# Second FFN: gate/up block sums moved from accumulating DMA to the vector engine, and the low half of the last plain tile gathered into one buffer

A Trainium2 kernel in raw Bass, reviewed for correctness before it was run.

## The reference

~~~python
import math
import jax, jax.numpy as jnp
from jax import lax
import numpy as np
D_MODEL = 1024
BATCH = 1
SEQ = 512
DEPTH = 1
D_MIX = D_MODEL
D_POOL = D_MIX // 2
POOL_WINDOWS = (2, 4, 8, 16)
N_POOL_GROUPS = len(POOL_WINDOWS)
POOL_GROUP = D_POOL // N_POOL_GROUPS
D_GMLP = D_MIX - D_POOL
N_GMLP_HEADS = 8
GMLP_HEAD = D_GMLP // N_GMLP_HEADS
CHUNK = 128
D_FF = 2816
N_SUB = 3
N_MOD = 3
EPS = 1e-6
HALF_STEP = 0.5
kernel_name = "hybrid_pool_gmlp_macaron_adaln"
def rms_norm(x, g):
    xf = x.astype(jnp.float32)
    r = lax.rsqrt(jnp.mean(xf * xf, axis=-1, keepdims=True) + EPS)
    return (xf * r).astype(x.dtype) * g
def layer_norm(x, g, b):
    xf = x.astype(jnp.float32)
    mu = jnp.mean(xf, axis=-1, keepdims=True)
    var = jnp.mean(jnp.square(xf - mu), axis=-1, keepdims=True)
    return ((xf - mu) * lax.rsqrt(var + EPS)).astype(x.dtype) * g + b
def modulate(h, shift, scale):
    return h * (1.0 + scale[:, None, :]) + shift[:, None, :]
def swiglu(h, w_in, w_out):
    gu = h @ w_in
    g, u = jnp.split(gu, 2, axis=-1)
    return (jax.nn.silu(g) * u) @ w_out
def causal_multiscale_pool(xp, w_pool, pool_scale):
    B, S, _ = xp.shape
    xg = xp.reshape(B, S, N_POOL_GROUPS, POOL_GROUP)
    xf = xg.astype(jnp.float32)
    cs = jnp.cumsum(xf, axis=1)
    pos = jnp.arange(S, dtype=jnp.int32)
    outs = []
    for i, w in enumerate(POOL_WINDOWS):
        c_i = cs[:, :, i]
        c_prev = jnp.pad(c_i[:, :-w], ((0, 0), (w, 0), (0, 0)))
        cnt = jnp.minimum(pos + 1, w).astype(jnp.float32)[None, :, None]
        outs.append((c_i - c_prev) / cnt - xf[:, :, i])
    pooled = jnp.stack(outs, axis=2).astype(xp.dtype)
    mixed = jnp.einsum('bsgc,gcd->bsgd', pooled, w_pool)
    return mixed.reshape(B, S, D_POOL) * pool_scale
def chunked_spatial_gating(zb, ln_g, ln_b, w_spatial, b_spatial):
    B, S, _ = zb.shape
    z = jax.nn.gelu(zb)
    u, v = jnp.split(z, 2, axis=-1)
    v = layer_norm(v, ln_g, ln_b)
    vc = v.reshape(B, S // CHUNK, CHUNK, N_GMLP_HEADS, GMLP_HEAD)
    mask = jnp.tril(jnp.ones((CHUNK, CHUNK), dtype=bool))
    ws = jnp.where(mask[None], w_spatial, jnp.zeros((), w_spatial.dtype))
    sv = jnp.einsum('hts,bnshc->bnthc', ws, vc)
    sv = sv + jnp.transpose(b_spatial)[None, None, :, :, None]
    return u * sv.reshape(B, S, D_GMLP)
def setup_inputs(seed: int = 0) -> dict:
    key = jax.random.key(seed)
    ks = jax.random.split(key, 24)
    f32 = jnp.float32
    L, D = DEPTH, D_MODEL
    def nrm(k, shape, fan_in):
        return jax.random.normal(k, shape, f32) * (fan_in ** -0.5)
    def gain(k, shape):
        return 1.0 + 0.05 * jax.random.normal(k, shape, f32)
    return {
        "x": jax.random.normal(ks[0], (BATCH, SEQ, D), f32),
        "c": jax.random.normal(ks[1], (BATCH, D), f32),
        "w_ada": nrm(ks[2], (L, D, N_SUB * N_MOD * D), D),
        "b_ada": 0.02 * jax.random.normal(ks[3], (L, N_SUB * N_MOD * D), f32),
        "norm_ffn1_g": gain(ks[4], (L, D)),
        "ffn1_w_in": nrm(ks[5], (L, D, 2 * D_FF), D),
        "ffn1_w_out": nrm(ks[6], (L, D_FF, D), D_FF),
        "norm_mix_g": gain(ks[7], (L, D)),
        "w_mix_in": nrm(ks[8], (L, D, D_POOL + 2 * D_GMLP), D),
        "w_pool": nrm(ks[9], (L, N_POOL_GROUPS, POOL_GROUP, POOL_GROUP), POOL_GROUP),
        "pool_scale": gain(ks[10], (L, D_POOL)),
        "gmlp_ln_g": gain(ks[11], (L, D_GMLP)),
        "gmlp_ln_b": 0.02 * jax.random.normal(ks[12], (L, D_GMLP), f32),
        "w_spatial": nrm(ks[13], (L, N_GMLP_HEADS, CHUNK, CHUNK), CHUNK),
        "b_spatial": gain(ks[14], (L, N_GMLP_HEADS, CHUNK)),
        "w_mix_out": nrm(ks[15], (L, D_MIX, D), D_MIX),
        "norm_ffn2_g": gain(ks[16], (L, D)),
        "ffn2_w_in": nrm(ks[17], (L, D, 2 * D_FF), D),
        "ffn2_w_out": nrm(ks[18], (L, D_FF, D), D_FF),
        "norm_final_g": gain(ks[19], (D,)),
    }
def reference(x, c, w_ada, b_ada, norm_ffn1_g, ffn1_w_in, ffn1_w_out,
              norm_mix_g, w_mix_in, w_pool, pool_scale, gmlp_ln_g, gmlp_ln_b,
              w_spatial, b_spatial, w_mix_out, norm_ffn2_g, ffn2_w_in, ffn2_w_out,
              norm_final_g):
    B = x.shape[0]
    c_act = jax.nn.silu(c)
    for l in range(DEPTH):
        mod = (c_act @ w_ada[l] + b_ada[l]).reshape(B, N_SUB, N_MOD, D_MODEL)
        h = modulate(rms_norm(x, norm_ffn1_g[l]), mod[:, 0, 0], mod[:, 0, 1])
        x = x + HALF_STEP * mod[:, 0, 2][:, None, :] * swiglu(h, ffn1_w_in[l], ffn1_w_out[l])
        h = modulate(rms_norm(x, norm_mix_g[l]), mod[:, 1, 0], mod[:, 1, 1])
        proj = h @ w_mix_in[l]
        xa = proj[..., :D_POOL]
        zb = proj[..., D_POOL:]
        ya = causal_multiscale_pool(xa, w_pool[l], pool_scale[l])
        yb = chunked_spatial_gating(zb, gmlp_ln_g[l], gmlp_ln_b[l], w_spatial[l], b_spatial[l])
        mix = jnp.concatenate([ya, yb], axis=-1) @ w_mix_out[l]
        x = x + mod[:, 1, 2][:, None, :] * mix
        h = modulate(rms_norm(x, norm_ffn2_g[l]), mod[:, 2, 0], mod[:, 2, 1])
        x = x + HALF_STEP * mod[:, 2, 2][:, None, :] * swiglu(h, ffn2_w_in[l], ffn2_w_out[l])
    return rms_norm(x, norm_final_g)
_drawn_inputs = setup_inputs
def setup_inputs(seed=0):
    import zlib
    import numpy as np
    out = dict(_drawn_inputs(seed))
    spreads = {}
    factors = {'norm_ffn1_g': 2.728,
     'pool_scale': 2.871,
     'gmlp_ln_g': 4.97,
     'gmlp_ln_b': 27.477,
     'b_spatial': 3.495,
     'norm_ffn2_g': 3.579}
    for name, (base, spread) in spreads.items():
        noise = np.random.default_rng([zlib.crc32(name.encode()), seed]).standard_normal(out[name].shape)
        drawn = base * np.exp(spread * noise) if base else spread * noise
        out[name] = __import__('jax').numpy.asarray(drawn.astype(out[name].dtype))
    for name, factor in factors.items():
        out[name] = (out[name] * factor).astype(out[name].dtype)
    return out
~~~

## The kernel before

This version passed the check below.

Parts that the change does not touch are left out, as marked.

~~~python
from contextlib import ExitStack
import concourse.bass as bass
from concourse import mybir
P = 128
F32 = mybir.dt.float32
F32R = mybir.dt.float32r
ALU = mybir.AluOpType
ACT = mybir.ActivationFunctionType
EPS = 1e-6
HALF_STEP = 0.5
POOL_WINDOWS = (2, 4, 8, 16)
PAD = max(POOL_WINDOWS)
def build_program(nc, x, c, w_ada, b_ada, norm_ffn1_g, ffn1_w_in, ffn1_w_out, norm_mix_g, w_mix_in,
                  w_pool, pool_scale, gmlp_ln_g, gmlp_ln_b, w_spatial, b_spatial, w_mix_out,
                  norm_ffn2_g, ffn2_w_in, ffn2_w_out, norm_final_g, out):
    T, D = x.shape[1], x.shape[2]
    F = ffn1_w_out.shape[1]
    HEADS = w_spatial.shape[1]
    HC = D // 2 // HEADS
    KD, KF, KH = D // P, F // P, D // 2 // P
    NT = T // P
    NMOD = w_ada.shape[2] // P
    TILES = 2 * KD
    FULL = TILES * P
    PLAIN = (6, 2)
    UP1 = 0
    MIXIN = UP1 + PLAIN[0]
    MIXOUT = MIXIN + 2 + KD // 2
    UP2 = MIXOUT + KD // 2
    UP_AT, P_AT = (UP1, UP2), (0, PLAIN[0])
    NORM_OF = (0, 2)
    assert T == 512 and KF % 2 == 0 and D == 1024 and HEADS * HC == D // 2 and HC == 64
    FIRST = 2 * KD
    X_EVEN, X_ODD = (6, 0, 2, 4), (7, 5, 1, 3)
    FIRST_BANK = (7, 5)
    UNIT = 4 * P
    UNITS = (NMOD - FIRST) // 4
    Q = 32
    LINKS = KD + 2
    KA = KD // 2
    NQ = P // Q
    TH = T // 2
    HALVES = (slice(0, TH), slice(TH, T))
    LAST_BANK = (5, 3)
    MIX_LAST = ((2, 3), (5, 6))
    SPREAD = {1: (4, 6), 2: (4, 2)}
    def steps_of(ks, half):
        return [(k, slice(0, T) if half is None else HALVES[half], half) for k in ks]
    STEPS = {0: steps_of(range(KD), None),
             1: steps_of(range(KD // 2), 0) + steps_of(range(KD // 2), 1) + steps_of(range(KD // 2, KD), None),
             2: steps_of(range(KD), 0) + steps_of(range(KD), 1)}
    SCALED = (0, 1, 3, 4)
    HSUM_AT = ((0, HALVES[0]), (0, HALVES[1]), (KD // 2, HALVES[1]), (KD // 2, HALVES[0]))
    HSUMS = (1, 1 + KD // 2, 1 + KD, 1 + KD + KD // 2)
    HALVED = (0, 1, 2, MIXIN + 1)
    GF = KF // 2
    BL = KD // 2 * P
    SW = 7 * BL
    DN = GF * P
    D1_AT = SW - DN
    NS = tuple(KF - p for p in PLAIN)
    N0 = tuple(GF - p for p in PLAIN)
    PIECES = ((0, 2), (2, 5), (5, 7))
    EARLY, EARLY_K = (2, 4), 2 * BL // P
    def up_item(f, n):
        return n + (KD if n >= N0[f] else 0)
    def down_item(f, g, m):
        return N0[f] + m + g * (KD + GF)
    UP_ITEMS = tuple({up_item(f, n) for n in range(NS[f])} for f in range(2))
    def pieces(f, i):
        return sum(3 if j in UP_ITEMS[f] else 1 for j in range(i))
    def landed(f, i):
        return 16 * sum(3 if j in UP_ITEMS[f] else 2 for j in range(i % 2, i + 1, 2))
    def paired(f, i):
        return 32 * sum(1 for j in range(i % 2, i + 1, 2) if j in UP_ITEMS[f])
    def added(f, i):
        return 16 * sum(1 for j in range(i % 2, i + 1, 2) if j in UP_ITEMS[f])
    ADA_PLAIN = {0: (0,), 1: (1, 2), 4: (3,)}
    ADA_IN = ((0, 2, 20, 21, 22, 23), (1, 3))
    HOSTED = ({down_item(0, g, m): 5 + 10 * g + n for g, ms in enumerate(((0, 1, 2, 3, 4, 5, 7), (0, 1, 2, 3, 4)))
               for n, m in enumerate(ms)},
              {down_item(1, 0, m): 24 + m for m in range(4)})
    DRIPS = ((4,), (12, 13, 14))
    TAKES = ((0, 2), (2, 8), (8, 12), (12, 13), (13, 14))
# ... lines 85 to 93 left out
    LONG_LAG = {1: KD * KD, 2: KD + 2}
    H_AT = {0: 0, 1: KD, 2: KD + len(STEPS[1])}
    X_AT = {0: 0, 1: KD - 1, 2: 2 * KD - 3}
    SQ_AT = {0: 0, 1: KD, 2: 2 * KD - 1}
    LAST_AT = {0: 0, 1: 2, 2: 6}
    DONE_AT = {1: 0, 2: 2, 3: 5}
    def square_at(n, m):
        return m % 2 * 2 if n == 1 else 0
    LAST_SQ = {1: (1, 2), 2: (4, 6), 3: (7, 8)}
# ... lines 103 to 107 left out
    NV = at
    ctx = ExitStack()
    with ctx:
        def sb(name, shape, dt=F32, scope=ctx):
            return scope.enter_context(nc.sbuf_tensor(name, shape, dt))
        def sem(name):
            return ctx.enter_context(nc.semaphore(name))
        xT = sb("xT", [P, KD, T])
        with ExitStack() as over_w:
            sw_raw = sb("sw_raw", [P, 2, SW], F32, over_w)
            sw_hi = sb("sw_hi", [P, SW], F32R, over_w)
            sw_lo_b = sb("sw_lo_b", [P, SW - D1_AT], F32R, over_w)
            ev = sb("ev", [P, 9, TH], F32, over_w)
        with ExitStack() as over_w:
            last_hi = sb("last_hi", [P, FULL], F32R, over_w)
            last_lo_b = sb("last_lo_b", [P, KA * P], F32R, over_w)
        ada_raw = sb("ada_raw", [P, 2, KA // 2, UNIT])
        beside_w = sb("beside_w", [P, UNIT])
        w_raw2 = sb("w_raw", [P, 2, FULL])
        w_split = sb("w_split", [P, 2, 2, FULL], F32R)
        w_raw = [w_raw2[:, 0], w_raw2[:, 1]]
        w_hi = [w_split[:, 0, 0], w_split[:, 1, 0]]
        w_lo = [w_split[:, 0, 1], w_split[:, 1, 1]]
        ada_part = sb("ada_part", [P, UNITS, UNIT // Q])
        fold = sb("fold", [P, P])
# ... lines 133 to 140 left out
        small = sb("small", [P, 64])
        with ExitStack() as over_h:
            vrow = sb("vrow", [P, P], F32, over_h)
        with ExitStack() as over_h:
            out_tok = sb("out_tok", [P, NT, D], F32, over_h)
        h_hi = sb("h_hi", [P, KD, T], F32R)
# ... lines 147 to 156 left out
        with ExitStack() as over_a:
            v_raw = sb("v_raw", [P, 2, FULL], F32, over_a)
            v_split = sb("v_split", [P, 2, FULL], F32R, over_a)
        with ExitStack() as over_a:
            y_hi = sb("y_hi", [P, KD, T], F32R, over_a)
            y_lo = sb("y_lo", [P, KD, T], F32R, over_a)
# ... lines 163 to 171 left out
            ws_raw = sb("ws_raw", [P, HEADS, P], F32, over_a)
            wsT = sb("wsT", [P, HEADS, P], F32, over_a)
        with ExitStack() as over_a:
            before_more = sb("before_more", [P, 8 * KA * TH + 2 * GF * T], F32, over_a)
            more_raw = sb("more_raw", [P, 2, KA // 2, UNIT], F32, over_a)
        with ExitStack() as over_a:
            before_xs = sb("before_xs", [P, 8 * KA * TH + GF * T + (GF - KD) * T], F32, over_a)
            xs = sb("xs", [P, KD, T], F32, over_a)
        with ExitStack() as over_a:
            before_first = sb("before_first", [P, 8 * KA * TH + KA * T], F32, over_a)
            sw_first = sb("sw_first", [P, SW], F32, over_a)
        with ExitStack() as over_a:
            before_last = sb("before_last", [P, 8 * KA * TH + GF * T + 16], F32, over_a)
            last_lo_a = sb("last_lo_a", [P, KD * P], F32R, over_a)
        sums_hi = sb("sums_hi", [P, 4, KA, TH], F32R)
        sums_lo = sb("sums_lo", [P, 4, KA, TH], F32R)
        b_hi = sb("b_hi", [P, GF, T], F32R)
        b_lo = sb("b_lo", [P, GF, T], F32R)
        aside = sb("aside", [P, 16])
        sw_lo_a = sb("sw_lo_a", [P, 5 * BL], F32R)
        with ExitStack() as over_top:
            last_lo_c = sb("last_lo_c", [P, KA * P], F32R, over_top)
        drip = sb("drip", [P, UNIT])
        ps = ctx.enter_context(nc.psum_tensor("ps", [P, 8, T], F32))
        SUM, MOD = 6, 7
        MOD_ODD = 5
        mv = small[:, 0:2 * NT].rearrange("p (t s) -> p t s", s=2)
        rstd_in = small[:, 8:8 + NT]
        rstd = small[:, 12:12 + NT]
        minus_half = small[:, 16:16 + NT]
        inv_count = small[:, 20:20 + PAD]
# ... lines 203 to 336 left out
        def v_view(w):
            return w.rearrange("p (k n) -> p k n", n=KH * P)
        def sw_slot(f, i):
            return sw_first[:] if f and i == 0 else sw_raw[:, i % 2]
        def sw_block(ring, j):
# ... lines 342 to 360 left out
        def _(sp):
# ... lines 362 to 425 left out
            w_down = [w[0].rearrange("(k p) n -> p k n", p=P) for w in (ffn1_w_out, ffn2_w_out)]
            def host_free(f, i):
                if i - 2 in HOSTED[f]:
                    sp.wait_ge(ada_link, used(HOSTED[f][i - 2]))
            def sw_free(f, i, whole=True):
                if f and i == 0:
                    sp.wait_ge(y_ready, KD)
                elif f and i == 1:
                    sp.wait_ge(lo_ready, UP2 + 1)
                    sp.wait_ge(last_lo_ready, 3)
                    sp.wait_ge(chunk_done, UP2 + 1)
                elif i < 2:
                    sp.wait_ge(lo_ready, UP_AT[f] + PLAIN[f] - 1 + i)
                    if i:
                        sp.wait_ge(chunk_done, UP_AT[f] + PLAIN[f] - 1)
                else:
                    sp.wait_ge(sw_lo_ready[f], pieces(f, i - 1))
                    if whole:
                        host_free(f, i)
            def load_up(f, n):
                i, tile = up_item(f, n), PLAIN[f] + n
                s = i % 2
                apart = i - 2 in UP_ITEMS[f] and (f, i) != (1, 2)
                if not apart:
                    sw_free(f, i)
                cols = slice(tile * P, (tile + 1) * P)
                to = sw_slot(f, i).rearrange("p (j k n) -> p j k n", k=KA, n=P)
                for c, blocks in enumerate((((0, 0, 0), (1, 0, 1)), ((4, 0, 1), (3, 1, 0)), ((6, 1, 1),))):
                    if apart:
                        sp.wait_ge(sw_lo_ready[f], pieces(f, i - 2) + c + 1)
                        if c == 0:
                            sp.wait_ge(sw_added[f][s], added(f, i - 2))
                    for j, h, side in blocks:
                        sp.dma_start(to[:, j], w_two[f][:, h, :, side, cols])\
                          .then_inc((sw_pair if j in (0, 4) else sw_full)[f][s], 16)
            def load_down2(f, g, m):
                i = down_item(f, g, m)
                s = i % 2
                sw_free(f, i, False)
                to = sw_raw[:, s, 0:DN].rearrange("p (k n) -> p k n", n=P)
                for k0, k1 in ((0, GF // 2), (GF // 2, GF)):
                    sp.dma_start(to[:, k0:k1], w_down[f][:, g * GF + k0:g * GF + k1, m * P:(m + 1) * P])\
                      .then_inc(sw_full[f][s], 16)
                if i in HOSTED[f]:
# ... lines 470 to 491 left out
            for m in range(KD):
# ... lines 493 to 495 left out
                if m in (KD - 3, KD - 2):
                    sp.wait_ge(sw_used[0], pieces(0, up_item(0, NS[0] - 1) + 1))
                    load_v(w_mix_in, m - (KD - 3))
            sp.wait_ge(sw_lo_ready[0], pieces(0, down_item(0, 1, KD - 1) + 1))
            sp.wait_ge(ada_link, used(19))
            for q in range(2):
# ... lines 502 to 532 left out
                sp.dma_start(out[0, t * P:(t + 1) * P, :], out_tok[:, t, :]).then_inc(out_full, 16)
            sp.wait_ge(out_full, 16 * NT)
        @block.gpsimd
        def _(pool):
            nc.gpsimd.memset(ident[:], 0.0).then_inc(consts, 1)
            pool.wait_ge(consts, 1)
            nc.gpsimd.affine_select(out=ident[:], in_=ident[:], compare_op=ALU.not_equal, fill=1.0,
                                    base=0, pattern=[[-1, P]], channel_multiplier=1).then_inc(consts, 1)
            nc.gpsimd.memset(minus_half, -0.5).then_inc(consts, 1)
            def add_late(f):
                for n in range(NS[f]):
                    i = up_item(f, n)
                    to = sw_slot(f, i).rearrange("p (j c) -> p j c", c=BL)
                    pool.wait_ge(sw_pair[f][i % 2], paired(f, i))
                    nc.gpsimd.dma_start(to[:, 4], to[:, 0], accum_op=ALU.add).then_inc(sw_added[f][i % 2], 16)
            add_late(0)
            pool.wait_ge(last_done, 2)
            nc.gpsimd.memset(xa[:, :, 0:PAD], 0.0).then_inc(pads, 1)
            nc.gpsimd.memset(window[:, :, 0:PAD], 0.0).then_inc(pads, 1)
            pool.wait_ge(ws_full, 16)
            nc.gpsimd.affine_select(out=ws_raw[:], in_=ws_raw[:], compare_op=ALU.is_ge, fill=0.0,
                                    base=0, pattern=[[0, HEADS], [-1, P]], channel_multiplier=1)\
                .then_inc(ws_masked, 1)
            pool.wait_ge(ln_stat, NT)
            nc.gpsimd.tensor_scalar(rstd_in, mv[:, :, 1], EPS, 0.0, ALU.add, ALU.add).then_inc(ln_eps, 1)
# ... lines 558 to 572 left out
                    d *= 2
                    n += 1
                    src = dst
                    if d < w:
                        ins.then_inc(win_link, 1)
                        link += 1
                        pool.wait_ge(win_link, link)
                    else:
                        ins.then_inc(win_ready, 1)
            add_late(1)
        @block.scalar
        def _(act):
            def split_hi(number):
                raw, hi, lo = ring(number)
                act.wait_ge(raw_full[number % 2], number // 2 * 32 + 32)
                if number >= 2:
                    act.wait_ge(chunk_done, number - 1)
                nc.scalar.copy(hi, raw).then_inc(hi_ready, 1)
            def h_his(n, i0, i1):
                for i in range(i0, i1):
                    k, cols, half = STEPS[n][i]
                    act.wait_ge(scaled, H_AT[n] + i + 1)
                    src = xs[:, k, cols] if n != 1 else work[:, SCALED[i % 4], cols]
                    nc.scalar.activation(h_hi[:, k, cols], src, ACT.Identity,
                                         bias=mod_col(3 * n, k)).then_inc(h_hi_ready, 1)
            def root(n, half):
                act.wait_ge(sum_done, 2 * (n - 1) + half + 1)
                c = slice(half * NT // 2, (half + 1) * NT // 2)
                nc.scalar.activation(r_tok[:, c], ps[:, MOD, c], ACT.Sqrt, bias=eps_col,
                                     scale=1.0 / D).then_inc(root_ready, 1)
# ... lines 603 to 613 left out
            def split_hi_last():
                act.wait_ge(raw_full[1], (UP2 + 1) // 2 * 32 + 32)
                act.wait_ge(ada_link, used(23))
                nc.scalar.copy(last_hi[:], w_raw[1]).then_inc(last_hi_ready, 1)
            def split_hi_lead(g, half):
                act.wait_ge(raw_full[half] if half or g else lead_full, 32 if half or g else 16)
# ... lines 620 to 678 left out
            def copy_out(m):
                act.wait_ge(out_T, m + 1)
                src = ps[:, SUM, :].rearrange("p (t f) -> p t f", t=NT)
                nc.scalar.copy(out_tok[:, :, bass.ds(m * P, P)], src).then_inc(out_copied, 1)
            def plain_silu(f, j):
                act.wait_ge(chunk_done, UP_AT[f] + j + 1)
                if P_AT[f] + j:
# ... lines 686 to 694 left out
                                     scale=-1.0 if r == 2 else 1.0).then_inc(hsum_hi[f], 1)
            def cast_up(f, n, c):
                i = up_item(f, n)
                if i == 0:
                    act.wait_ge(chunk_done, UP_AT[f] + PLAIN[f] - 1)
                elif i - 1 in UP_ITEMS[f]:
                    act.wait_ge(sw_used[f], pieces(f, i - 1) + c + 1)
                else:
                    act.wait_ge(sw_used[f], pieces(f, i) - 1 if c == 0 else pieces(f, i))
                act.wait_ge(sw_sum[f], 3 * n + c + 1)
                if c == 1:
                    act.wait_ge(sw_added[f][i % 2], added(f, i))
                j0, j1 = PIECES[c]
                if c == 1 and n == N0[f]:
                    j0 = EARLY[1]
                nc.scalar.copy(sw_hi[:, j0 * BL:j1 * BL], sw_slot(f, i)[:, j0 * BL:j1 * BL])\
                    .then_inc(sw_hi_ready[f], 1)
            def cast_up_early(f):
                n = N0[f]
                i = up_item(f, n)
                act.wait_ge(sw_used[f], pieces(f, i) - 1)
                act.wait_ge(sw_sum[f], 3 * n + 2)
                c = slice(EARLY[0] * BL, EARLY[1] * BL)
                nc.scalar.copy(sw_hi[:, c], sw_raw[:, i % 2, c]).then_inc(early_hi[f], 1)
            def cast_down_early(f, g):
                i = down_item(f, g, 0)
                act.wait_ge(sw_used[f], pieces(f, i) - 2)
                act.wait_ge(sw_full[f][i % 2], landed(f, i))
                nc.scalar.copy(down_hi(0)[:, 0:EARLY_K * P], sw_raw[:, i % 2, 0:EARLY_K * P]).then_inc(early_hi[f], 1)
            def cast_down(f, g, m):
                i = down_item(f, g, m)
                act.wait_ge(sw_used[f], pieces(f, i) - 1 if m == 0 else pieces(f, i - 1))
                act.wait_ge(sw_full[f][i % 2], landed(f, i))
                c = slice(0 if m else EARLY_K * P, DN)
                nc.scalar.copy(down_hi(m)[:, c], sw_raw[:, i % 2, c]).then_inc(sw_hi_ready[f], 1)
            def keep_sum(f, n, j):
                act.wait_ge(q_done[f], 3 * n + 1 + j)
                if n:
                    act.wait_ge(gate_ready[f], n)
                nc.scalar.copy(keep[:, j], ps[:, n % 2 * 2, 0:TH]).then_inc(q_kept[f], 1)
            def keep_five(f, n):
                act.wait_ge(sw_used[f], pieces(f, up_item(f, n)) + 1)
                if n:
                    act.wait_ge(up1_ready[f], n)
                nc.scalar.copy(keep[:, 3], ps[:, n % 2 * 2 + 1, TH:T]).then_inc(q_kept[f], 1)
            def keep_third(f, n):
                act.wait_ge(sw_used[f], pieces(f, up_item(f, n)) + 2)
                nc.scalar.copy(keep[:, 2], ps[:, n % 2 * 2, 0:TH]).then_inc(q_kept[f], 1)
            def silu_both(f, n):
                act.wait_ge(gate_ready[f], n + 1)
# ... lines 745 to 747 left out
            def product_hi(f, n):
                act.wait_ge(b_prod[f], 2 * n + 2)
                nc.scalar.copy(b_hi[:, (PLAIN[f] + n) % GF, :], work[:, 1, :]).then_inc(b_hi_ready[f], 1)
            def up_slot(f, n):
                chained = up_item(f, n) and up_item(f, n) - 1 in UP_ITEMS[f]
# ... lines 753 to 878 left out
            h_his(2, 3, 6)
            root(2, 1)
            h_his(2, 6, len(STEPS[2]))
            plain_silu(1, 0)
            hsum_split(1, 0)
            for c in range(3):
                cast_up(1, 0, c)
            hsum_split(1, 1)
            hsum_split(1, 2)
            plain_hi(1, 0)
            plain_silu(1, 1)
            first_group(1)
            for n in range(N0[1], NS[1]):
                up_slot(1, n)
            for m in range(KD - 1):
                cast_down(1, 1, m + 1)
                if m == 0:
                    product_hi(1, NS[1] - 1)
                    nc.scalar.activation(dummy, ones[:, 0:1], ACT.Sqrt)
                square(m, 2)
# ... lines 899 to 906 left out
        def _(dve):
            def split_lo(number):
                raw, hi, lo = ring(number)
                dve.wait_ge(hi_ready, number + 1)
                nc.vector.tensor_tensor(lo, raw, hi.bitcast(F32), ALU.subtract).then_inc(lo_ready, 1)
            def split_lo_part(number, part):
                raw, hi, lo = ring(number)
                if part:
                    dve.wait_ge(hi_ready, number + 1)
                else:
                    dve.wait_ge(hi_half, HALVED.index(number) + 1)
                c = slice(part * FULL // 2, (part + 1) * FULL // 2)
                ins = nc.vector.tensor_tensor(lo[:, c], raw[:, c], hi[:, c].bitcast(F32), ALU.subtract)
                ins.then_inc(lo_ready if part else lo_half, 1)
            def split_lo_last():
                dve.wait_ge(last_hi_ready, 1)
                for to, c in ((last_lo_b, slice(0, KA * P)), (last_lo_c, slice(KA * P, KD * P)),
                              (last_lo_a, slice(KD * P, FULL))):
                    nc.vector.tensor_tensor(to[:], w_raw[1][:, c], last_hi[:, c].bitcast(F32), ALU.subtract)\
                        .then_inc(last_lo_ready, 1)
            def split_lo_lead(g, half):
                dve.wait_ge(hi_ready if half else hi_half, g + 1)
                for j in range(2):
                    hi, lo = (pair_view(w, j)[:, g, half * KA:(half + 1) * KA, :] for w in (w_hi, w_lo))
                    ins = nc.vector.tensor_tensor(lo, two_view(half)[:, g, j], hi.bitcast(F32), ALU.subtract)
                ins.then_inc(lo_ready if half else lo_half, 1)
            def invert(n, r):
                dve.wait_ge(root_ready, n)
                nc.vector.reciprocal(r, r).then_inc(r_ready, 1)
# ... lines 936 to 958 left out
            def lo_step(n, i):
                k, cols, half = STEPS[n][i]
                dve.wait_ge(h_hi_ready, H_AT[n] + i + 1)
                nc.vector.scalar_tensor_tensor(
                    h_lo[:, k, cols], xs[:, k, cols] if n != 1 else work[:, SCALED[i % 4], cols],
                    mod_col(3 * n, k),
                    h_hi[:, k, cols].bitcast(F32), ALU.add, ALU.subtract).then_inc(h_ready, 1)
            def norm(n, i0, i1):
                def last_lo(i):
                    return len(STEPS[n]) - 1 if i == len(STEPS[n]) - 1 else i - (1 if i < LONG_LAG[n] else 2)
                for i in range(i0, i1):
# ... lines 970 to 1059 left out
            def hsum_1(f):
                nc.vector.tensor_tensor(xs[:, 0:KA, lo_half_cols], xs[:, 0:KA, lo_half_cols],
                                        xs[:, 0:KA, hi_half_cols], ALU.subtract).then_inc(hsum_ready[f], 1)
            def hsum_3(f):
                dve.wait_ge(hsum_ready[f], 1)
                for k in range(KA):
                    nc.vector.scalar_tensor_tensor(xs[:, k, hi_half_cols], xs[:, KA + k, hi_half_cols],
                                                   shift_diff[:, k:k + 1], xs[:, k, hi_half_cols],
                                                   ALU.add, ALU.subtract).then_inc(hsum_ready[f], 1)
            def hsum_2(f):
                dve.wait_ge(hsum_ready[f], 1 + KA)
# ... lines 1071 to 1074 left out
            def hsum_4(f):
                dve.wait_ge(hsum_ready[f], 1 + 2 * KA)
                for k in range(KA):
                    nc.vector.scalar_tensor_tensor(xs[:, KA + k, lo_half_cols], xs[:, KA + k, hi_half_cols],
                                                   mod_col(3 * NORM_OF[f], KA + k), xs[:, KA + k, lo_half_cols],
                                                   ALU.subtract, ALU.subtract).then_inc(hsum_ready[f], 1)
            def hsum_rest(f, r):
                dve.wait_ge(hsum_hi[f], r + 1)
                k0, cols = HSUM_AT[r]
                if r == 2:
                    nc.vector.scalar_tensor_tensor(sums_lo[:, r], xs[:, k0:k0 + KA, cols], -1.0,
                                                   sums_hi[:, r].bitcast(F32), ALU.mult, ALU.subtract)\
                        .then_inc(hsum_lo[f], 1)
                else:
                    nc.vector.tensor_tensor(sums_lo[:, r], xs[:, k0:k0 + KA, cols], sums_hi[:, r].bitcast(F32),
                                            ALU.subtract).then_inc(hsum_lo[f], 1)
            def plain_product(f, j):
                dve.wait_ge(silu_ready, P_AT[f] + j + 1)
                if P_AT[f] + j:
                    dve.wait_ge(a_ready, P_AT[f] + j)
                nc.vector.scalar_tensor_tensor(work[:, 1, :], work[:, 0, :], -1.0, ps[:, 2 * (j % 2) + 1, :],
                                               ALU.mult, ALU.mult).then_inc(prod_ready, 1)
            def plain_lo(f, j):
                dve.wait_ge(a_hi_ready, P_AT[f] + j + 1)
                nc.vector.tensor_tensor(b_lo[:, j, :], work[:, 1, :], b_hi[:, j, :].bitcast(F32), ALU.subtract)\
                    .then_inc(a_ready, 1)
            def add_blocks(f, n, c0=0, c1=3):
                i = up_item(f, n)
                for c in range(c0, c1):
                    if c == 0:
                        dve.wait_ge(sw_full[f][i % 2], landed(f, i))
                        dve.wait_ge(sw_pair[f][i % 2], paired(f, i))
                    else:
                        dve.wait_ge(sw_sum[f], 3 * n + c)
                    to, a, b = (sw_slot(f, i)[:, j * BL:(j + 1) * BL] for j in ((1, 1, 6), (2, 1, 0), (5, 2, 3))[c])
                    nc.vector.tensor_tensor(to, a, b, ALU.add).then_inc(sw_sum[f], 1)
            def rest_up(f, n, c):
                i = up_item(f, n)
                dve.wait_ge(sw_hi_ready[f], pieces(f, i) + c + 1)
                if i == 0 and c == 2:
                    dve.wait_ge(chunk_done, UP_AT[f] + PLAIN[f])
                j0, j1 = PIECES[c]
                skip = (EARLY[1] - EARLY[0]) * BL if c == 1 and n == N0[f] else 0
                nc.vector.tensor_tensor(lo_piece(c)[:, skip:], sw_slot(f, i)[:, j0 * BL + skip:j1 * BL],
                                        sw_hi[:, j0 * BL + skip:j1 * BL].bitcast(F32), ALU.subtract)\
                    .then_inc(sw_lo_ready[f], 1)
            def rest_up_early(f):
                i = up_item(f, N0[f])
                dve.wait_ge(early_hi[f], 2)
                c = slice(EARLY[0] * BL, EARLY[1] * BL)
                nc.vector.tensor_tensor(sw_lo_a[:, c], sw_raw[:, i % 2, c], sw_hi[:, c].bitcast(F32), ALU.subtract)\
                    .then_inc(early_lo[f], 1)
            def rest_down_early(f, g):
                i = down_item(f, g, 0)
                dve.wait_ge(early_hi[f], 3 if g else 1)
                c = slice(0, EARLY_K * P)
                nc.vector.tensor_tensor(down_lo(0)[:, c], sw_raw[:, i % 2, c], down_hi(0)[:, c].bitcast(F32),
                                        ALU.subtract).then_inc(early_lo[f], 1)
            def rest_down(f, g, m):
                i = down_item(f, g, m)
                dve.wait_ge(sw_hi_ready[f], pieces(f, i) + 1)
                c = slice(0 if m else EARLY_K * P, DN)
                nc.vector.tensor_tensor(down_lo(m)[:, c], sw_raw[:, i % 2, c], down_hi(m)[:, c].bitcast(F32),
                                        ALU.subtract).then_inc(sw_lo_ready[f], 1)
            def late_up(f, n):
                dve.wait_ge(q_kept[f], 4 * n + 4)
# ... lines 1141 to 1150 left out
            def product_of(f, n):
                dve.wait_ge(s_ready[f], n + 1)
                dve.wait_ge(up1_ready[f], n + 1)
                if n:
                    dve.wait_ge(b_ready[f], n)
                nc.vector.tensor_tensor(work[:, 1, TH:T], silu_2[:, 1], up_late, ALU.mult).then_inc(b_prod[f], 1)
                dve.wait_ge(sw_used[f], pieces(f, up_item(f, n)) + 3)
                nc.vector.tensor_tensor(work[:, 1, 0:TH], silu_2[:, 0], ps[:, n % 2 * 2, 0:TH], ALU.mult)\
# ... lines 1159 to 1334 left out
            split_lo(MIXIN + 2)
            dve.wait_ge(h_ready, H_AT[1] + len(STEPS[1]))
            ada_own(20)
            split_lo(MIXIN + 3)
# ... lines 1339 to 1345 left out
            for t in range(NT):
                nc.vector.tensor_scalar(v_tok[:, t, :], v_tok[:, t, :], mv[:, t, 0:1], rstd[:, t:t + 1],
                                        ALU.subtract, ALU.mult).then_inc(ln_link, 1)
            dve.wait_ge(mix_full, 16 * (3 + HEADS))
            for t in range(NT):
# ... lines 1351 to 1356 left out
            for g, w in enumerate(POOL_WINDOWS):
# ... lines 1358 to 1367 left out
                nc.vector.tensor_tensor(pooled[:, g, 0:w], pooled[:, g, 0:w], xa[:, g, PAD:PAD + w],
                                        ALU.subtract).then_inc(pooled_ready, 1)
            split_lo(MIXOUT)
            ada_own(21)
# ... lines 1372 to 1393 left out
            nc.vector.tensor_tensor(y_lo[:, KD - 1, :], pooled[:, KH - 1, :],
                                    y_hi[:, KD - 1, :].bitcast(F32), ALU.subtract).then_inc(y_ready, 1)
            nc.vector.memset(work[:, 1, :], 0.0).then_inc(sq_added, 1)
            ada_own(22)
# ... lines 1398 to 1434 left out
            norm(2, 8, len(STEPS[2]))
            dve.wait_ge(h_ready, H_AT[2] + len(STEPS[2]))
            hsum_1(1)
            plain_product(1, 0)
# ... lines 1439 to 1489 left out
        def _(pe):
            def product(dst, w_h, w_l, a_h, a_l, start, stop):
                nc.tensor.matmul(dst, w_h, a_h, start=start, stop=False)
                nc.tensor.matmul(dst, w_h, a_l, start=False, stop=False)
# ... lines 1494 to 1554 left out
            pe.wait_ge(consts, 2)
            pe.wait_ge(vec_full, 16 * len(rows))
            nc.tensor.transpose(ps[:, SUM, 0:NV], vrow[0:NV, :], ident[0:NV, 0:NV]).then_inc(vec_T, 1)
            for t in range(NT):
# ... lines 1559 to 1615 left out
            def plain(f, j):
                number = UP_AT[f] + j
                hi, lo = (w.rearrange("p (s k n) -> p s k n", s=2, n=P) for w in ring(number)[1:])
                for g in range(2):
                    if g == 0:
                        pe.wait_ge(lo_half, HALVED.index(number) + 1)
                    else:
                        pe.wait_ge(lo_ready, number + 1)
                    for k in range(KD):
                        ins = product(ps[:, 2 * (j % 2) + g, :], hi[:, g, k, :], lo[:, g, k, :], h_hi[:, k, :],
                                      h_lo[:, k, :], k == 0, k == KD - 1)
                ins.then_inc(chunk_done, 1)
            def last_lo(g, k):
                if g:
                    return last_lo_a[:, k * P:(k + 1) * P]
                return last_lo_b[:, k * P:(k + 1) * P] if k < KA else last_lo_c[:, (k - KA) * P:(k - KA + 1) * P]
            def plain_last():
                hi = last_hi.rearrange("p (s k n) -> p s k n", s=2, n=P)
                for g in range(2):
                    pe.wait_ge(last_lo_ready, 2 + g)
                    for k in range(KD):
                        ins = product(ps[:, 2 + g, :], hi[:, g, k, :], last_lo(g, k), h_hi[:, k, :], h_lo[:, k, :],
                                      k == 0, k == KD - 1)
                ins.then_inc(chunk_done, 1)
            def half_product(j, dst, src_hi, src_lo, start, stop):
                w_h, w_l = sw_block(sw_hi, j), lo_block(j)
                for k in range(KA):
                    nc.tensor.matmul(dst, w_h[:, k, :], src_hi[:, k, :], start=start and k == 0, stop=False,
                                     skip_group_check=True)
                    nc.tensor.matmul(dst, w_h[:, k, :], src_lo[:, k, :], start=False, stop=False,
                                     skip_group_check=True)
# ... lines 1647 to 1649 left out
            def strassen(f, n):
# ... lines 1651 to 1657 left out
                if f == 0 and n == 0:
                    pe.wait_ge(hsum_lo[f], 4)
                pe.wait_ge(sw_lo_ready[f], pieces(f, i) + 1)
                half_product(0, ps[:, a, t0], h_hi[:, 0:KA, t0], h_lo[:, 0:KA, t0], True, False)\
                    .then_inc(q_done[f], 1)
# ... lines 1663 to 1667 left out
                else:
                    pe.wait_ge(sw_lo_ready[f], pieces(f, i) + 2)
                pe.wait_ge(q_kept[f], 4 * n + 1)
                if f and n == 0:
# ... lines 1672 to 1675 left out
                if n == N0[f]:
                    pe.wait_ge(sw_lo_ready[f], pieces(f, i) + 2)
                pe.wait_ge(q_kept[f], 4 * n + 3)
                if f and n == 0:
                    pe.wait_ge(hsum_lo[f], 3)
                half_product(4, ps[:, a, t0], sums_hi[:, 1], sums_lo[:, 1], False, False).then_inc(sw_used[f], 1)
                pe.wait_ge(sw_lo_ready[f], pieces(f, i) + 3)
                half_product(5, ps[:, b, t1], h_hi[:, KA:KD, t1], h_lo[:, KA:KD, t1], False, True)\
                    .then_inc(q_done[f], 1)
# ... lines 1685 to 1688 left out
            def b_tile(f, g, k):
                if g == 0 and k < PLAIN[f]:
                    pe.wait_ge(a_ready, P_AT[f] + k + 1)
                else:
                    pe.wait_ge(b_ready[f], g * GF + k - PLAIN[f] + 1)
            def down2(f, g, m, between=None):
                if m:
                    pe.wait_ge(sw_lo_ready[f], pieces(f, down_item(f, g, m)) + 1)
                else:
                    pe.wait_ge(early_lo[f], 3 if g else 1)
# ... lines 1699 to 1705 left out
                for k in range(GF):
                    if m == 0:
                        b_tile(f, g, k)
                        if k == EARLY_K:
                            pe.wait_ge(sw_lo_ready[f], pieces(f, down_item(f, g, 0)) + 1)
                    if between:
                        between(k)
# ... lines 1713 to 1745 left out
            pe.wait_ge(x_new, KD - 2)
            pe.wait_ge(sw_lo_ready[0], pieces(0, down_item(0, 1, KD - 1)) + 1)
            down2_half(KD - 1, 0)
            pe.wait_ge(mod_link, 2 * (P // Q))
# ... lines 1750 to 1866 left out
            pe.wait_ge(x_new, X_AT[2] + KD - 2)
            pe.wait_ge(sw_lo_ready[1], pieces(1, down_item(1, 1, KD - 1)) + 1)
            down2_half(KD - 1, 0)
            transpose_out(KD - 2)
# ... lines 1871 to 1874 left out
_INS = ["x", "c", "w_ada", "b_ada", "norm_ffn1_g", "ffn1_w_in", "ffn1_w_out", "norm_mix_g", "w_mix_in",
        "w_pool", "pool_scale", "gmlp_ln_g", "gmlp_ln_b", "w_spatial", "b_spatial", "w_mix_out",
        "norm_ffn2_g", "ffn2_w_in", "ffn2_w_out", "norm_final_g"]
def kernel(**inputs):
# ... lines 1879 to 1884 left out
    for name in _INS:
        a = _np.ascontiguousarray(inputs[name])
        arrays[f"in_{name}_dram"] = a
        args.append(nc.dram_tensor(f"in_{name}_dram", a.shape, _mybir.dt.from_np(a.dtype),
                                   kind="ExternalInput").ap())
    x = inputs["x"]
    args.append(nc.dram_tensor("out_dram", x.shape, _mybir.dt.from_np(_np.dtype(x.dtype)),
# ... lines 1892 to 1896 left out
~~~

## The change

For the second FFN, the sum of block 0 into block 4 moves from an accumulating DMA on the GpSimd queue to a fourth vector-engine add, so no DMA round trip stands between landing and the cast of blocks 2 to 4. The low parts of the last plain tile, kept in three scattered pieces, become one tensor `last_lo` produced by a single subtract. That tensor lies over the start of `b_hi`, so `sw_first` moves by 16 columns, `plain_silu(1, 1)` goes ahead of `plain_hi(1, 0)`, and `plain_lo(1, 0)` gains one wait. The first FFN keeps the DMA add.

~~~diff
--- before.py
+++ after.py
@@ -66,8 +66,10 @@
         return n + (KD if n >= N0[f] else 0)
     def down_item(f, g, m):
         return N0[f] + m + g * (KD + GF)
     UP_ITEMS = tuple({up_item(f, n) for n in range(NS[f])} for f in range(2))
+    ADDS = (((1, 1, 6), (2, 1, 0), (5, 2, 3)), ((1, 1, 6), (2, 1, 0), (4, 4, 0), (5, 2, 3)))
+    CAST_AFTER = ((1, 2, 3), (1, 3, 4))
     def pieces(f, i):
         return sum(3 if j in UP_ITEMS[f] else 1 for j in range(i))
     def landed(f, i):
         return 16 * sum(3 if j in UP_ITEMS[f] else 2 for j in range(i % 2, i + 1, 2))
@@ -119,9 +121,8 @@
             sw_lo_b = sb("sw_lo_b", [P, SW - D1_AT], F32R, over_w)
             ev = sb("ev", [P, 9, TH], F32, over_w)
         with ExitStack() as over_w:
             last_hi = sb("last_hi", [P, FULL], F32R, over_w)
-            last_lo_b = sb("last_lo_b", [P, KA * P], F32R, over_w)
         ada_raw = sb("ada_raw", [P, 2, KA // 2, UNIT])
         beside_w = sb("beside_w", [P, UNIT])
         w_raw2 = sb("w_raw", [P, 2, FULL])
         w_split = sb("w_split", [P, 2, 2, FULL], F32R)
@@ -177,21 +178,19 @@
         with ExitStack() as over_a:
             before_xs = sb("before_xs", [P, 8 * KA * TH + GF * T + (GF - KD) * T], F32, over_a)
             xs = sb("xs", [P, KD, T], F32, over_a)
         with ExitStack() as over_a:
-            before_first = sb("before_first", [P, 8 * KA * TH + KA * T], F32, over_a)
+            before_first = sb("before_first", [P, 8 * KA * TH + KA * T + 16], F32, over_a)
             sw_first = sb("sw_first", [P, SW], F32, over_a)
         with ExitStack() as over_a:
-            before_last = sb("before_last", [P, 8 * KA * TH + GF * T + 16], F32, over_a)
-            last_lo_a = sb("last_lo_a", [P, KD * P], F32R, over_a)
+            before_last = sb("before_last", [P, 8 * KA * TH + 16], F32, over_a)
+            last_lo = sb("last_lo", [P, FULL], F32R, over_a)
         sums_hi = sb("sums_hi", [P, 4, KA, TH], F32R)
         sums_lo = sb("sums_lo", [P, 4, KA, TH], F32R)
         b_hi = sb("b_hi", [P, GF, T], F32R)
         b_lo = sb("b_lo", [P, GF, T], F32R)
         aside = sb("aside", [P, 16])
         sw_lo_a = sb("sw_lo_a", [P, 5 * BL], F32R)
-        with ExitStack() as over_top:
-            last_lo_c = sb("last_lo_c", [P, KA * P], F32R, over_top)
         drip = sb("drip", [P, UNIT])
         ps = ctx.enter_context(nc.psum_tensor("ps", [P, 8, T], F32))
         SUM, MOD = 6, 7
         MOD_ODD = 5
@@ -431,9 +430,9 @@
                 if f and i == 0:
                     sp.wait_ge(y_ready, KD)
                 elif f and i == 1:
                     sp.wait_ge(lo_ready, UP2 + 1)
-                    sp.wait_ge(last_lo_ready, 3)
+                    sp.wait_ge(last_lo_ready, 1)
                     sp.wait_ge(chunk_done, UP2 + 1)
                 elif i < 2:
                     sp.wait_ge(lo_ready, UP_AT[f] + PLAIN[f] - 1 + i)
                     if i:
@@ -452,9 +451,9 @@
                 to = sw_slot(f, i).rearrange("p (j k n) -> p j k n", k=KA, n=P)
                 for c, blocks in enumerate((((0, 0, 0), (1, 0, 1)), ((4, 0, 1), (3, 1, 0)), ((6, 1, 1),))):
                     if apart:
                         sp.wait_ge(sw_lo_ready[f], pieces(f, i - 2) + c + 1)
-                        if c == 0:
+                        if c == 0 and f == 0:
                             sp.wait_ge(sw_added[f][s], added(f, i - 2))
                     for j, h, side in blocks:
                         sp.dma_start(to[:, j], w_two[f][:, h, :, side, cols])\
                           .then_inc((sw_pair if j in (0, 4) else sw_full)[f][s], 16)
@@ -538,15 +537,16 @@
             pool.wait_ge(consts, 1)
             nc.gpsimd.affine_select(out=ident[:], in_=ident[:], compare_op=ALU.not_equal, fill=1.0,
                                     base=0, pattern=[[-1, P]], channel_multiplier=1).then_inc(consts, 1)
             nc.gpsimd.memset(minus_half, -0.5).then_inc(consts, 1)
-            def add_late(f):
+            def add_late():
+                f = 0
                 for n in range(NS[f]):
                     i = up_item(f, n)
                     to = sw_slot(f, i).rearrange("p (j c) -> p j c", c=BL)
                     pool.wait_ge(sw_pair[f][i % 2], paired(f, i))
                     nc.gpsimd.dma_start(to[:, 4], to[:, 0], accum_op=ALU.add).then_inc(sw_added[f][i % 2], 16)
-            add_late(0)
+            add_late()
             pool.wait_ge(last_done, 2)
             nc.gpsimd.memset(xa[:, :, 0:PAD], 0.0).then_inc(pads, 1)
             nc.gpsimd.memset(window[:, :, 0:PAD], 0.0).then_inc(pads, 1)
             pool.wait_ge(ws_full, 16)
@@ -578,9 +578,8 @@
                         link += 1
                         pool.wait_ge(win_link, link)
                     else:
                         ins.then_inc(win_ready, 1)
-            add_late(1)
         @block.scalar
         def _(act):
             def split_hi(number):
                 raw, hi, lo = ring(number)
@@ -700,10 +699,10 @@
                 elif i - 1 in UP_ITEMS[f]:
                     act.wait_ge(sw_used[f], pieces(f, i - 1) + c + 1)
                 else:
                     act.wait_ge(sw_used[f], pieces(f, i) - 1 if c == 0 else pieces(f, i))
-                act.wait_ge(sw_sum[f], 3 * n + c + 1)
-                if c == 1:
+                act.wait_ge(sw_sum[f], len(ADDS[f]) * n + CAST_AFTER[f][c])
+                if c == 1 and f == 0:
                     act.wait_ge(sw_added[f][i % 2], added(f, i))
                 j0, j1 = PIECES[c]
                 if c == 1 and n == N0[f]:
                     j0 = EARLY[1]
@@ -712,9 +711,9 @@
             def cast_up_early(f):
                 n = N0[f]
                 i = up_item(f, n)
                 act.wait_ge(sw_used[f], pieces(f, i) - 1)
-                act.wait_ge(sw_sum[f], 3 * n + 2)
+                act.wait_ge(sw_sum[f], len(ADDS[f]) * n + 2)
                 c = slice(EARLY[0] * BL, EARLY[1] * BL)
                 nc.scalar.copy(sw_hi[:, c], sw_raw[:, i % 2, c]).then_inc(early_hi[f], 1)
             def cast_down_early(f, g):
                 i = down_item(f, g, 0)
@@ -884,10 +883,10 @@
             for c in range(3):
                 cast_up(1, 0, c)
             hsum_split(1, 1)
             hsum_split(1, 2)
+            plain_silu(1, 1)
             plain_hi(1, 0)
-            plain_silu(1, 1)
             first_group(1)
             for n in range(N0[1], NS[1]):
                 up_slot(1, n)
             for m in range(KD - 1):
@@ -919,12 +918,10 @@
                 ins = nc.vector.tensor_tensor(lo[:, c], raw[:, c], hi[:, c].bitcast(F32), ALU.subtract)
                 ins.then_inc(lo_ready if part else lo_half, 1)
             def split_lo_last():
                 dve.wait_ge(last_hi_ready, 1)
-                for to, c in ((last_lo_b, slice(0, KA * P)), (last_lo_c, slice(KA * P, KD * P)),
-                              (last_lo_a, slice(KD * P, FULL))):
-                    nc.vector.tensor_tensor(to[:], w_raw[1][:, c], last_hi[:, c].bitcast(F32), ALU.subtract)\
-                        .then_inc(last_lo_ready, 1)
+                nc.vector.tensor_tensor(last_lo[:], w_raw[1], last_hi[:].bitcast(F32), ALU.subtract)\
+                    .then_inc(last_lo_ready, 1)
             def split_lo_lead(g, half):
                 dve.wait_ge(hi_ready if half else hi_half, g + 1)
                 for j in range(2):
                     hi, lo = (pair_view(w, j)[:, g, half * KA:(half + 1) * KA, :] for w in (w_hi, w_lo))
@@ -1094,20 +1091,22 @@
                     dve.wait_ge(a_ready, P_AT[f] + j)
                 nc.vector.scalar_tensor_tensor(work[:, 1, :], work[:, 0, :], -1.0, ps[:, 2 * (j % 2) + 1, :],
                                                ALU.mult, ALU.mult).then_inc(prod_ready, 1)
             def plain_lo(f, j):
+                if f and j == 0:
+                    dve.wait_ge(sw_lo_ready[1], 3)
                 dve.wait_ge(a_hi_ready, P_AT[f] + j + 1)
                 nc.vector.tensor_tensor(b_lo[:, j, :], work[:, 1, :], b_hi[:, j, :].bitcast(F32), ALU.subtract)\
                     .then_inc(a_ready, 1)
-            def add_blocks(f, n, c0=0, c1=3):
+            def add_blocks(f, n, c0=0, c1=4):
                 i = up_item(f, n)
-                for c in range(c0, c1):
+                for c in range(c0, min(c1, len(ADDS[f]))):
                     if c == 0:
                         dve.wait_ge(sw_full[f][i % 2], landed(f, i))
                         dve.wait_ge(sw_pair[f][i % 2], paired(f, i))
                     else:
-                        dve.wait_ge(sw_sum[f], 3 * n + c)
-                    to, a, b = (sw_slot(f, i)[:, j * BL:(j + 1) * BL] for j in ((1, 1, 6), (2, 1, 0), (5, 2, 3))[c])
+                        dve.wait_ge(sw_sum[f], len(ADDS[f]) * n + c)
+                    to, a, b = (sw_slot(f, i)[:, j * BL:(j + 1) * BL] for j in ADDS[f][c])
                     nc.vector.tensor_tensor(to, a, b, ALU.add).then_inc(sw_sum[f], 1)
             def rest_up(f, n, c):
                 i = up_item(f, n)
                 dve.wait_ge(sw_hi_ready[f], pieces(f, i) + c + 1)
@@ -1624,18 +1623,14 @@
                     for k in range(KD):
                         ins = product(ps[:, 2 * (j % 2) + g, :], hi[:, g, k, :], lo[:, g, k, :], h_hi[:, k, :],
                                       h_lo[:, k, :], k == 0, k == KD - 1)
                 ins.then_inc(chunk_done, 1)
-            def last_lo(g, k):
-                if g:
-                    return last_lo_a[:, k * P:(k + 1) * P]
-                return last_lo_b[:, k * P:(k + 1) * P] if k < KA else last_lo_c[:, (k - KA) * P:(k - KA + 1) * P]
             def plain_last():
-                hi = last_hi.rearrange("p (s k n) -> p s k n", s=2, n=P)
+                hi, lo = (w.rearrange("p (s k n) -> p s k n", s=2, n=P) for w in (last_hi, last_lo))
+                pe.wait_ge(last_lo_ready, 1)
                 for g in range(2):
-                    pe.wait_ge(last_lo_ready, 2 + g)
                     for k in range(KD):
-                        ins = product(ps[:, 2 + g, :], hi[:, g, k, :], last_lo(g, k), h_hi[:, k, :], h_lo[:, k, :],
+                        ins = product(ps[:, 2 + g, :], hi[:, g, k, :], lo[:, g, k, :], h_hi[:, k, :], h_lo[:, k, :],
                                       k == 0, k == KD - 1)
                 ins.then_inc(chunk_done, 1)
             def half_product(j, dst, src_hi, src_lo, start, stop):
                 w_h, w_l = sw_block(sw_hi, j), lo_block(j)
~~~

## The check

The check is the build for the chip, then a run in the instruction-level simulator with its race detector on. The run must end, and the outputs must be finite and agree with the reference within bounds. The ways it can end:

A. it passes
B. a data race: two accesses to the same memory (SBUF, PSUM or DRAM) that nothing orders, a PSUM bank conflict among them
C. a semaphore race: a wait that different increments can meet, or an increment or clear that is not ordered with a wait and can change what the wait sees
D. deadlock or hang: instructions wait on each other for ever, whether the build finds the cycle, the simulator stops, or the run times out
E. NaN or inf turns up in an output or on the way
F. wrong values: finite, but they differ from the reference by more than the check allows
G. a read of memory that was never written or still holds another tile's data, or an access out of bounds
H. the build refuses the kernel: no space, an operand or instruction that the hardware rules do not allow, or a check of the builder such as low-precision accumulation
I. the chip stops the program with an error

## The review, before the run

Sizes used: KA=4, TH=256, T=512, GF=11, BL=512, SW=3584, FULL=2048, UP2=16, PLAIN=(6,2), N0=(5,9), NS=(16,20). Offsets below are fp32 columns from the start of the overlaid area.

**Overlay of `last_lo`.** `b_hi` is 8192..13824 and `b_lo` is 13824..19456. `last_lo` is now 8208..10256, inside `b_hi[0..4]`. `sw_first` is 10256..13840, so it is disjoint from `last_lo` but reaches 16 columns into `b_lo[0]`. `xs` starts at 15360 and the sums end at 8192, so neither is touched.

**`last_lo` against `b_hi`.** PE reads `last_lo` in `plain_last`, which ends with `chunk_done` at 18. The first `b_hi` write is `plain_hi(1, 0)`. It now follows `plain_silu(1, 1)`, which waits `chunk_done >= UP_AT[1]+1+1 = 18`. That closes the hazard.

The swap could deadlock if `plain_silu` waited on `a_ready`. `plain_product` carries its own `a_ready` wait, which suggests that the elided silu wait is on `prod_ready` (7). The vector engine meets that right after `hsum_1(1)`.

**`sw_first` against `b_lo[0]`.** `plain_lo(1, 0)` now waits `sw_lo_ready[1] >= 3`, which is `rest_up(1,0,2)`, the last reader of block 6. The vector engine waits on its own increment, so that `rest_up` must come earlier in its stream.

The elided order can be inferred. The old `last_lo_a` (13840..14864) lay under `b_lo[0]`. The old `plain_lo(1,0)` therefore also had to follow `chunk_done` 18, and the visible vector wait for that value is inside `rest_up(1,0,2)`. The order is very likely right.

**When `last_lo` is written.** `split_hi_last` waits `used(23)`. `ada_own(22)` already follows the last `y_ready`, so the mix temporaries under 8208..10256 should be dead. `y_hi` and `y_lo` end at 8192.

**`last_lo_ready`.** There is now one increment, and the shown waits in SP and PE are both 1. The inner `last_lo(i)` in `norm` is local and does not shadow the tensor elsewhere.

**`sw_sum` counts.** The second FFN makes 4 adds per tile. `cast_up` waits 4n+1, 4n+3 and 4n+4:
- Block 1 is ready after add 0.
- Blocks 2 and 4 are ready after adds 1 and 2.
- Block 5 is ready after add 3.

`cast_up_early` needs only blocks 2 and 3, and 4n+2 suffices. The first FFN keeps 3 adds through `min(c1, len(ADDS[f]))` and CAST_AFTER (1,2,3).

**Landing.** Add 0 waits `landed` (3×16) and `paired` (2×16), so blocks 0 and 4 are present before `(4, 4, 0)`.

**Least trusted: block 0 reuse in the second FFN.** `load_up` no longer waits `sw_added`. Piece 0 of item i may overwrite block 0 once `rest_up(.., 0)` of item i-2 is done. `(4, 4, 0)` reads block 0, and cast 0 does not wait for it, so only vector program order protects that read.

Where `add_blocks(f, n)` is called whole before the rests, this holds. It is the same order that already protected add 1, which also reads block 0. If the elided code splits the call at n=N0 and puts adds 2 and up after `rest_up(N0, 0)`, item 19's DMA would race with it.

Finishing the adds before the ordinary rests is likely the natural order. An elided call with an explicit `c1=3` would starve cast 2, but the default of 4 suggests open-ended calls.

**Ring reuse elsewhere.** `load_up(1, 2)` still goes through `sw_free`, with `sw_lo_ready >= 3`. That implies `chunk_done` 18, so `last_hi` is free. Item 1 waits for `w_raw[1]` to be consumed through `last_lo_ready >= 1`.

**Numerics, space and build.** The fp32 add computes the same sum. The allocation does not grow. The bitcast and rearrange forms match ones already used.

Chances: A 0.66, B 0.13, C 0.03, D 0.10, E 0.01, F 0.03, G 0.02, H 0.02, I 0.00.
Forecast: A.

## The result

The version passed the check.

## An earlier try

An earlier version of this change failed with a data race:

~~~text
RaceCondition: Single-core race (core 0)
WRITE(b_lo) without proper synchronization with prior op READ(sw_first) which is DVE instruction #634, but this WRITE is only synchronized with DVE instructions through #626.
Prior Instruction I-3508 : DVE TensorTensor wait:S[chunk_done]>=18 out=[dt.float32r@sw_lo_b_set+384:[[1408, 128], [1, 1024]]] in=[dt.float32@sw_first_set+2560:[[3584, 128], [1, 1024]], dt.float32@sw_hi_set+2560:[[3584, 128], [1, 1024]]] op=AluOpType.subtract  update:S[sw_lo_ready_1]++1
Current Instruction I-3510 : DVE TensorTensor wait:S[a_hi_ready]>=7 out=[dt.float32r@b_lo_set:[[5632, 128], [1, 512]]] in=[dt.float32@work_set+512:[[2560, 128], [1, 512]], dt.float32@b_hi_set:[[5632, 128], [1, 512]]] op=AluOpType.subtract  update:S[a_ready]++1
~~~

From that version to this one:

~~~diff
--- before.py
+++ after.py
@@ -1086,18 +1086,20 @@
                     nc.vector.tensor_tensor(sums_lo[:, r], xs[:, k0:k0 + KA, cols], sums_hi[:, r].bitcast(F32),
                                             ALU.subtract).then_inc(hsum_lo[f], 1)
             def plain_product(f, j):
                 dve.wait_ge(silu_ready, P_AT[f] + j + 1)
                 if P_AT[f] + j:
                     dve.wait_ge(a_ready, P_AT[f] + j)
                 nc.vector.scalar_tensor_tensor(work[:, 1, :], work[:, 0, :], -1.0, ps[:, 2 * (j % 2) + 1, :],
                                                ALU.mult, ALU.mult).then_inc(prod_ready, 1)
             def plain_lo(f, j):
+                if f and j == 0:
+                    dve.wait_ge(sw_lo_ready[1], 3)
                 dve.wait_ge(a_hi_ready, P_AT[f] + j + 1)
                 nc.vector.tensor_tensor(b_lo[:, j, :], work[:, 1, :], b_hi[:, j, :].bitcast(F32), ALU.subtract)\
                     .then_inc(a_ready, 1)
             def add_blocks(f, n, c0=0, c1=4):
                 i = up_item(f, n)
                 for c in range(c0, min(c1, len(ADDS[f]))):
                     if c == 0:
                         dve.wait_ge(sw_full[f][i % 2], landed(f, i))
                         dve.wait_ge(sw_pair[f][i % 2], paired(f, i))
~~~

## Why

**The decisive place: `sw_first` over `b_lo[0]`.** `last_lo` takes columns 8208 to 10256 of the overlaid area, so `sw_first` moves from 10240..13824 to 10256..13840. `b_lo` starts at 13824. Before the change `sw_first` ended exactly there. Now its last 16 columns lie in `b_lo[:, 0, :]`.

The last vector read of those columns is the third rest of the first item of the second FFN, `rest_up(1, 0, 2)`. It covers blocks 5 and 6, from column 5×512 = 2560. The first write over them is `plain_lo(1, 0)`.

The earlier try names this pair. Its read has `in=[dt.float32@sw_first_set+2560` and waits `chunk_done` at 18. Its write goes to `b_lo_set`. Both are vector instructions, and the read comes first in the queue. The detector did not accept queue order: the write was `only synchronized with DVE instructions through #626`, and the read was `#634`. The write's wait, `a_hi_ready` at 7, did not bring it past the read.

The only difference between that version and this one is `dve.wait_ge(sw_lo_ready[1], 3)`. `pieces(1, 0)` is 0 and each rest of the item adds one, so 3 is reached when the third rest has completed. The vector engine waits for its own increment. The report puts the reader ahead in the queue, so this cannot hang. A wait for 2 would leave the third rest unordered (not run).

**`last_lo` over `b_hi`.** `last_lo` lies under tiles 0 to 4 of `b_hi`. PE reads it until `plain_last` raises `chunk_done` to 18. `plain_hi(1, 0)` is the first writer of `b_hi[0]` in the second FFN. It now follows `plain_silu(1, 1)`, whose `act.wait_ge(chunk_done, UP_AT[f] + j + 1)` is 16+1+1 = 18. In the old order that wait came after the write, and PE could still have been reading (not run). The delay should cost little (not timed), because the vector queue already meets `chunk_done` 18 in the third rest, before `plain_lo(1, 0)`.

**`sw_sum`.** The second FFN makes four adds per tile. `CAST_AFTER[1]` is (1, 3, 4):
- Blocks 0 and 1 need add 0.
- Blocks 2 to 4 need adds 1 and 2.
- Block 5 needs add 3.

The early cast takes blocks 2 and 3 only, so 4n+2 is enough. With (1, 2, 3) kept, block 4 could be cast before its sum (not run). The first FFN keeps three adds, since `min(c1, len(ADDS[f]))` is 3 there with the default `c1`, and it keeps the accumulating DMA, which `add_late()` issues with `f = 0`.

**Block 0 reuse.** SP no longer waits for `sw_added` in the second FFN. It refills block 0 after `sw_lo_ready[f]` reaches `pieces(f, i - 2) + 1`. The add `(4, 4, 0)` reads block 0, so it must precede that first rest in the vector queue. The detector's words "through #626" suggest that one increment covers all earlier instructions of its engine. The calls that fix this order are left out above. The clean run shows no unordered pair but does not show the line.

**`last_lo_ready`.** One increment meets waits of 1 in SP and PE. A wait of 3 left in `sw_free` would have stopped SP for ever (not run).

The evidence does not settle which instruction `#626` is, nor why 16 spare columns stand before `last_lo`.

## On a chip

The pass leaves open whether a chip would have been harmed without the new wait: the skill page on VectorE (Perf Modes) measures stale same-engine reads after writes, whereas this pair is a write after a read, for which it gives no such measurement. The pass also says nothing about whether a fourth vector add costs less time than the DMA it replaces; no timing is shown.

## The review in hindsight

The forecast was right. The deciding step was working out the overlay in columns, which showed that `sw_first` "reaches 16 columns into `b_lo[0]`", and then matching this to the new wait: "`sw_lo_ready[1] >= 3`, which is `rest_up(1,0,2)`, the last reader of block 6". The earlier try failed at exactly that pair. The inference that the rest stands earlier in the vector queue is confirmed by its report, which lists the read as the prior instruction.

One wording is right but easy to misread. For block 0 the review says "only vector program order protects that read". The earlier try shows that the detector does not accept queue order between two vector instructions as order by itself. The block 0 case differs: the overwriting DMA waits for the increment of a vector instruction that must come after the add. The review also does not say why an engine should need a wait on its own increment, which is the point of the added line.

The least trust went to block 0, where the deciding calls are left out. The place that had really failed was the one it had already closed.

## What to carry to other kernels

When overlaid buffers move, even by a few columns, recompute every start and end and list the new overlaps. For each overlap, find the last access to the old tenant on each engine and DMA queue, and the first writer of the new one. If both are compute instructions on the same engine, TensorE apart, do not count queue order as order: the race detector refused it here, and the report was gone once a semaphore wait on the reader's own increment was added. Then check that this increment comes earlier in the same queue, so that the wait can be met.
